# Retiming the closing layer norm, the HGRN-to-output-projection handover, the first shared-key piece and the attention tail

A Trainium2 kernel in raw Bass, reviewed for correctness before it was run.

## The reference

~~~python
import math
import jax, jax.numpy as jnp
from jax import lax
import numpy as np
D_MODEL = 1024
BATCH = 1
SEQ = 256
DEPTH = 2
N_A_LAYERS = DEPTH // 2
N_B_LAYERS = DEPTH - N_A_LAYERS
HGRN_HEADS = 8
HGRN_DK = D_MODEL // HGRN_HEADS
HGRN_DV = D_MODEL // HGRN_HEADS
HGRN_CHUNK = 64
DIFF_HEADS = 8
DIFF_DH = D_MODEL // (2 * DIFF_HEADS)
DIFF_DV = 2 * DIFF_DH
Q_BLOCK = 128
N_EXPERTS = 16
N_GROUPS = 4
EXPERTS_PER_GROUP = N_EXPERTS // N_GROUPS
TOP_K = 2
D_EXPERT = 512
MOE_BLOCK = 128
DEEPNORM_ALPHA = (2.0 * DEPTH) ** 0.25
DEEPNORM_BETA = (8.0 * DEPTH) ** -0.25
LN_EPS = 1e-5
RMS_EPS = 1e-6
kernel_name = "yoco_hgrn2_diffattn_grouped_moe"
def layer_norm(x, g, b):
    xf = x.astype(jnp.float32)
    mu = jnp.mean(xf, axis=-1, keepdims=True)
    var = jnp.mean(jnp.square(xf - mu), axis=-1, keepdims=True)
    return ((xf - mu) * lax.rsqrt(var + LN_EPS) * g + b).astype(x.dtype)
def rms_norm(xf, g):
    return xf * lax.rsqrt(jnp.mean(jnp.square(xf), axis=-1, keepdims=True) + RMS_EPS) * g
def hgrn2_mixer(x, w_in, lb, norm_g, w_out):
    B, S, _ = x.shape
    H, DK, DV, C = HGRN_HEADS, HGRN_DK, HGRN_DV, HGRN_CHUNK
    f32 = jnp.float32
    proj = jnp.einsum('bsd,de->bse', x, w_in)
    q, fl, v, g = jnp.split(proj, 4, axis=-1)
    f = lb + (1.0 - lb) * jax.nn.sigmoid(fl.astype(f32))
    log_f = jnp.log(f)
    k = 1.0 - f
    def to_chunks(t):
        return t.astype(f32).reshape(B, S // C, C, H, t.shape[-1] // H).transpose(1, 0, 3, 2, 4)
    causal = jnp.tril(jnp.ones((C, C), dtype=bool))
    def step(state, inp):
        qc, kc, vc, lfc = inp
        b = jnp.cumsum(lfc, axis=2)
        ref = b[:, :, C // 2 - 1:C // 2, :]
        scores = jnp.einsum('bhtd,bhsd->bhts', qc * jnp.exp(b - ref), kc * jnp.exp(ref - b))
        scores = jnp.where(causal, scores, 0.0)
        o = (jnp.einsum('bhts,bhsv->bhtv', scores, vc)
             + jnp.einsum('bhtd,bhdv->bhtv', qc * jnp.exp(b), state))
        b_last = b[:, :, -1:, :]
        new_state = (jnp.exp(b_last)[:, :, 0, :, None] * state
                     + jnp.einsum('bhsd,bhsv->bhdv', kc * jnp.exp(b_last - b), vc))
        return new_state, o
    state0 = jnp.zeros((B, H, DK, DV), f32)
    _, o = lax.scan(step, state0, (to_chunks(q), to_chunks(k), to_chunks(v), to_chunks(log_f)))
    o = o.transpose(1, 0, 3, 2, 4).reshape(B, S, H, DV)
    o = rms_norm(o, norm_g).reshape(B, S, H * DV) * jax.nn.sigmoid(g.astype(f32))
    return jnp.einsum('bse,ed->bsd', o.astype(x.dtype), w_out)
def shared_kv(x, kv_w):
    B, S, _ = x.shape
    kv = jnp.einsum('bsd,de->bse', x, kv_w)
    kpart, vpart = jnp.split(kv, [2 * DIFF_HEADS * DIFF_DH], axis=-1)
    k = kpart.reshape(B, S, DIFF_HEADS, 2, DIFF_DH).transpose(0, 2, 3, 1, 4)
    v = vpart.reshape(B, S, DIFF_HEADS, DIFF_DV).transpose(0, 2, 1, 3)
    return k, v
def diff_attention(x, k, v, w_q, lam, subln_g, w_out, lambda_init):
    B, S, _ = x.shape
    H, DH, DV = DIFF_HEADS, DIFF_DH, DIFF_DV
    NB = S // Q_BLOCK
    q = jnp.einsum('bsd,de->bse', x, w_q).reshape(B, S, H, 2, DH).transpose(0, 2, 3, 1, 4)
    q = q * (DH ** -0.5)
    lamf = lam.astype(jnp.float32)
    lam_val = (jnp.exp(jnp.sum(lamf[0] * lamf[1])) - jnp.exp(jnp.sum(lamf[2] * lamf[3]))
               + lambda_init)
    q_blocks = q.reshape(B, H, 2, NB, Q_BLOCK, DH).transpose(3, 0, 1, 2, 4, 5)
    kpos = jnp.arange(S)
    def attend(inp):
        qb, bi = inp
        qpos = bi * Q_BLOCK + jnp.arange(Q_BLOCK)
        s = jnp.einsum('bhcqd,bhckd->bhcqk', qb, k).astype(jnp.float32)
        s = jnp.where(kpos[None, :] <= qpos[:, None], s, -jnp.inf)
        p = jax.nn.softmax(s, axis=-1)
        a = p[:, :, 0] - lam_val * p[:, :, 1]
        return jnp.einsum('bhqk,bhkv->bhqv', a.astype(v.dtype), v)
    o = lax.map(attend, (q_blocks, jnp.arange(NB)))
    o = o.transpose(1, 0, 3, 2, 4).reshape(B, S, H, DV).astype(jnp.float32)
    o = rms_norm(o, subln_g) * (1.0 - lambda_init)
    return jnp.einsum('bse,ed->bsd', o.reshape(B, S, H * DV).astype(x.dtype), w_out)
def moe_ffn(x, router_w, router_b, w_gate, w_up, w_down):
    B, S, D = x.shape
    NB = S // MOE_BLOCK
    xb = x.reshape(B, NB, MOE_BLOCK, D).transpose(1, 0, 2, 3).reshape(NB, B * MOE_BLOCK, D)
    expert_group = jnp.arange(N_EXPERTS) // EXPERTS_PER_GROUP
    def block(xt):
        probs = jax.nn.softmax((xt @ router_w).astype(jnp.float32), axis=-1)
        sel = probs + router_b
        gscore = lax.top_k(sel.reshape(-1, N_GROUPS, EXPERTS_PER_GROUP), TOP_K)[0].sum(-1)
        gbest = jnp.argmax(gscore, axis=-1)
        in_group = expert_group[None, :] == gbest[:, None]
        _, idx = lax.top_k(jnp.where(in_group, sel, -jnp.inf), TOP_K)
        gates = jnp.take_along_axis(probs, idx, axis=-1)
        gates = gates / jnp.sum(gates, axis=-1, keepdims=True)
        comb = jnp.sum(jax.nn.one_hot(idx, N_EXPERTS, dtype=jnp.float32) * gates[..., None], axis=1)
        h = (jax.nn.silu(jnp.einsum('td,edf->tef', xt, w_gate))
             * jnp.einsum('td,edf->tef', xt, w_up))
        h = h * comb[:, :, None].astype(h.dtype)
        return jnp.einsum('tef,efd->td', h, w_down)
    y = lax.map(block, xb)
    return y.reshape(NB, B, MOE_BLOCK, D).transpose(1, 0, 2, 3).reshape(B, S, D)
def setup_inputs(seed: int = 0) -> dict:
    key = jax.random.key(seed)
    ks = jax.random.split(key, 20)
    D = D_MODEL
    nrm = jax.random.normal
    f32 = jnp.float32
    d_a = HGRN_HEADS * HGRN_DK
    d_bq = 2 * DIFF_HEADS * DIFF_DH
    d_bv = DIFF_HEADS * DIFF_DV
    return {
        "x": nrm(ks[0], (BATCH, SEQ, D), f32),
        "a_w_in": nrm(ks[1], (N_A_LAYERS, D, 4 * d_a), f32) * D ** -0.5,
        "a_lb": nrm(ks[2], (N_A_LAYERS + 1, d_a), f32) * 0.1,
        "a_norm_g": 1.0 + 0.02 * nrm(ks[3], (N_A_LAYERS, HGRN_HEADS, HGRN_DV), f32),
        "a_w_out": nrm(ks[4], (N_A_LAYERS, d_a, D), f32) * d_a ** -0.5 * DEEPNORM_BETA,
        "kv_w": nrm(ks[5], (D, d_bq + d_bv), f32) * D ** -0.5,
        "b_w_q": nrm(ks[6], (N_B_LAYERS, D, d_bq), f32) * D ** -0.5,
        "b_lam": nrm(ks[7], (N_B_LAYERS, 4, DIFF_DH), f32) * 0.1,
        "b_subln_g": 1.0 + 0.02 * nrm(ks[8], (N_B_LAYERS, DIFF_DV), f32),
        "b_w_out": nrm(ks[9], (N_B_LAYERS, d_bv, D), f32) * d_bv ** -0.5 * DEEPNORM_BETA,
        "ln1_g": 1.0 + 0.02 * nrm(ks[10], (DEPTH, D), f32),
        "ln1_b": 0.02 * nrm(ks[11], (DEPTH, D), f32),
        "ln2_g": 1.0 + 0.02 * nrm(ks[12], (DEPTH, D), f32),
        "ln2_b": 0.02 * nrm(ks[13], (DEPTH, D), f32),
        "router_w": nrm(ks[14], (D, N_EXPERTS), f32) * D ** -0.5,
        "router_b": 0.01 * nrm(ks[15], (N_EXPERTS,), f32),
        "moe_w_gate": nrm(ks[16], (DEPTH, N_EXPERTS, D, D_EXPERT), f32) * D ** -0.5,
        "moe_w_up": nrm(ks[17], (DEPTH, N_EXPERTS, D, D_EXPERT), f32) * D ** -0.5,
        "moe_w_down": nrm(ks[18], (DEPTH, N_EXPERTS, D_EXPERT, D), f32) * D_EXPERT ** -0.5 * DEEPNORM_BETA,
    }
def reference(x, a_w_in, a_lb, a_norm_g, a_w_out, kv_w, b_w_q, b_lam, b_subln_g, b_w_out,
              ln1_g, ln1_b, ln2_g, ln2_b, router_w, router_b, moe_w_gate, moe_w_up, moe_w_down):
    lb_all = jnp.cumsum(jax.nn.softmax(a_lb.astype(jnp.float32), axis=0), axis=0)
    k_sh, v_sh = None, None
    for l in range(DEPTH):
        if l < N_A_LAYERS:
            mix = hgrn2_mixer(x, a_w_in[l], lb_all[l], a_norm_g[l], a_w_out[l])
        else:
            if l == N_A_LAYERS:
                k_sh, v_sh = shared_kv(x, kv_w)
            j = l - N_A_LAYERS
            lambda_init = 0.8 - 0.6 * math.exp(-0.3 * l)
            mix = diff_attention(x, k_sh, v_sh, b_w_q[j], b_lam[j], b_subln_g[j], b_w_out[j],
                                 lambda_init)
        x = layer_norm(DEEPNORM_ALPHA * x + mix, ln1_g[l], ln1_b[l])
        ffn = moe_ffn(x, router_w, router_b, moe_w_gate[l], moe_w_up[l], moe_w_down[l])
        x = layer_norm(DEEPNORM_ALPHA * x + ffn, ln2_g[l], ln2_b[l])
    return x
_drawn_inputs = setup_inputs
def setup_inputs(seed=0):
    import zlib
    import numpy as np
    out = dict(_drawn_inputs(seed))
    spreads = {}
    factors = {'a_norm_g': 4.729, 'b_subln_g': 5.101}
    for name, (base, spread) in spreads.items():
        noise = np.random.default_rng([zlib.crc32(name.encode()), seed]).standard_normal(out[name].shape)
        drawn = base * np.exp(spread * noise) if base else spread * noise
        out[name] = __import__('jax').numpy.asarray(drawn.astype(out[name].dtype))
    for name, factor in factors.items():
        out[name] = (out[name] * factor).astype(out[name].dtype)
    return out
~~~

## The kernel before

This version passed the check below.

Parts that the change does not touch are left out, as marked.

~~~python
import itertools
import math
from contextlib import ExitStack
import concourse.bass as bass
from concourse import mybir
F32 = mybir.dt.float32
F32R = mybir.dt.float32r
BF16 = mybir.dt.bfloat16
I32 = mybir.dt.int32
ALU = mybir.AluOpType
ACT = mybir.ActivationFunctionType
AX = mybir.AxisListType
P = 128
D = 1024
T = 256
TT = T // P
KT = D // P
LAYERS = 2
HEADS = 8
CHUNK = 64
DH = 64
E = 16
GROUPS = 4
F = 512
FT = F // P
SLOTS = 64
PAIRS = E // 2
COLS = 512
CHUNK_SIZE = KT // 2 * COLS
SHARE = 32
ALPHA = (2.0 * LAYERS) ** 0.25
LAMBDA_INIT = 0.8 - 0.6 * math.exp(-0.3 * 1)
LN_EPS = 1e-5
RMS_EPS = 1e-6
BIG = 1e30
TINY = 1e-37
SCALE = DH ** -0.5
SMALL = 8 * 16
ROUTER = 7 * 16
LOG_EXP = "natural_log_exp_and_others"
(F0, F1, V0, V1, Q0, Q1, G0, G1, AO0, AO1, K0, BQ0, K1, BQ1, BV0, BV1, BO0, BO1) = range(18)
COLUMNS = (F0, F1, Q0, Q1, K0, BQ0, K1, BQ1)
PIECES = ([(n, part) for n in range(F0, G1 + 1) for part in range(2)]
          + [(AO0, 0), (AO1, 0), (AO0, 1), (AO1, 1)]
          + [(n, part) for n in range(K0, BV1 + 1) for part in range(2)]
          + [(BO0, 0), (BO1, 0), (BO0, 1), (BO1, 1)])
A_PIECES = PIECES.index((K0, 0))
HALF_K = KT // 2
RING = 12
CHUNKS = 12
HI = 3
SPARE = 4
TWICE = 8
LAST = COLS + 64
ROUNDS = 8
FIRST_CHUNK = (A_PIECES, len(PIECES))
GATE, UP, DOWN = range(3)
BANK_A, BANK_B, BANK_C, BANK_D = 4, 5, 6, 7
TURN_BANKS = (BANK_C, BANK_D, 0, 1)
def chunk_of(matrix, part, e):
    return 4 * matrix + 2 * part + e
def piece_slot(i):
    return i % RING
def chunk_slot(layer, c):
    return (FIRST_CHUNK[layer] + c) % RING
def build(nc, ins, out):
    ctx = ExitStack()
    with ctx:
        def sb(name, shape, dt=F32):
            return ctx.enter_context(nc.sbuf_tensor(name, shape, dt))
        def sem(name):
            return ctx.enter_context(nc.semaphore(name))
        with nc.sbuf_tensor("ring_lo0", [P, RING // 2, HALF_K, COLS], F32R) as ring_lo0, \
                nc.sbuf_tensor("ring_lo1", [P, RING // 2, HALF_K, COLS], F32R) as ring_lo1, \
                nc.sbuf_tensor("w_hi", [P, HI, HALF_K, COLS], F32R) as w_hi, \
                nc.sbuf_tensor("x_hi", [P, KT, T], F32R) as x_hi:
            pass
        K = 256
        with nc.sbuf_tensor("before_tail", [P, (RING + SPARE) * CHUNK_SIZE], F32R), \
                nc.sbuf_tensor("tail", [P, CHUNK_SIZE + 54 * K], F32) as tail:
# ... lines 81 to 88 left out
        with nc.sbuf_tensor("rounded", [P, 54 * K], F32R) as rounded:
# ... lines 90 to 92 left out
        with nc.sbuf_tensor("x_lo", [P, KT, T], F32R) as x_lo:
# ... lines 94 to 102 left out
        with nc.sbuf_tensor("early_r", [P, 4 * K], F32R) as early_r:
# ... lines 104 to 111 left out
        ROWS_IN = 25 + 8 * KT
# ... lines 113 to 153 left out
        TURNED = 6
# ... lines 155 to 175 left out
        LATE = (CHUNK_SIZE, CHUNK_SIZE + 46 * K, 0, CHUNK_SIZE + 38 * K)
# ... lines 177 to 211 left out
        ps = ctx.enter_context(nc.psum_tensor("ps", [P, 8, COLS], F32))
# ... lines 213 to 364 left out
        def ln_col(i, bias, k):
# ... lines 366 to 369 left out
            return pcol[:, col:col + 1]
        def loads_before(slot_, piece, layers):
            count = sum(piece_slot(i) == slot_ for i in range(piece))
            for layer in range(layers):
# ... lines 374 to 393 left out
        def multiplied(i):
            n, part = PIECES[i]
            return (proj_ready, 2 * n + 2) if part else (half_done, n + 1)
        def chunk_read(number, matrix, part):
            if matrix == DOWN:
                return (yd_ps if part else down_half), number
            return (up_ps if matrix == UP else gate_ps), 2 * number - 1 + part
        GATHERS = PAIRS + 1
# ... lines 402 to 411 left out
        def _(sp):
# ... lines 413 to 419 left out
            ROWS = HALF_K * P
# ... lines 421 to 501 left out
            BOTH = (0, 1)
            NEXT_GATES = ((GATE, 0, BOTH), (GATE, 1, BOTH))
            NEXT_UPS = ((UP, 0, BOTH), (UP, 1, BOTH))
            DOWNS = ((DOWN, 0, BOTH), (DOWN, 1, BOTH))
            for layer in range(LAYERS):
# ... lines 507 to 542 left out
                def load_ln():
                    for j, name in enumerate(("ln2_g", "ln2_b")):
                        row = ins[name][layer:layer + 1, :]
                        sp.dma_start(ln2_gb[:, j, :], row.broadcast_to([P, D])).then_inc(ln_in, 16)
                if layer == 0:
                    for i in range(A_PIECES, len(PIECES)):
# ... lines 549 to 571 left out
        def _(pool):
# ... lines 573 to 614 left out
            def affine(i):
                ln_gb = ln2_gb if i % 2 else ln1_gb
                pool.wait_ge(ln_in, 32 * (i + 1))
                if i % 2 == 0:
# ... lines 619 to 621 left out
                    for t in range(TT):
                        pool.tensor_scalar(x[:, t, :], x[:, t, :], mv[:, t, 0:1], rs[:, 2, t:t + 1],
                                           ALU.subtract, ALU.mult).then_inc(xn_step, 1)
                    pool.wait_ge(xn_step, TT * (i // 2 + 1))
                for j, op in enumerate((ALU.mult, ALU.add)):
# ... lines 627 to 631 left out
            for layer in range(LAYERS):
# ... lines 633 to 659 left out
                step(pool.tensor_copy(xr_hi, x[:, :, :]))
                pool.tensor_tensor(xr_lo, x[:, :, :], xr_hi.bitcast(F32), ALU.subtract).then_inc(xs_ready, 1)
                if layer == 0:
                    pool.wait_ge(tp_ready, 4 * 2 + 4)
# ... lines 664 to 668 left out
            step(pool.tensor_tensor(last_cols, last_cols, ln2_gb[:, 0, LAST:D], ALU.mult))
            pool.tensor_tensor(last_cols, last_cols, ln2_gb[:, 1, LAST:D], ALU.add).then_inc(x_final_pool, 1)
        @block.scalar
        def _(act):
            act.wait_ge(consts_ready, 1)
            nc.scalar.activation(rs[:, 4, 0:1], ones[:, 0:1], ACT.Copy).then_inc(act_step, 1)
            def high(i):
# ... lines 676 to 678 left out
                if i == 0:
                    nc.scalar.activation(w_hi[:, 0, 2:4, :], ring[:, 0, 2:4, :], ACT.Copy).then_inc(hi_ready, 1)
                    return
                nc.scalar.activation(w_hi[:, i % HI, :, :].rearrange("p k n -> p (k n)"),
                                     ring[:, piece_slot(i), :, :].rearrange("p k n -> p (k n)"),
                                     ACT.Copy).then_inc(hi_ready, 1)
            def take(n, j, dst, sem_done, func=ACT.Copy):
                act.wait_ge(proj_ready, 2 * n + j + 1)
                nc.scalar.activation(dst, ps[:, 4 + 2 * (n % 2) + j, :], func).then_inc(sem_done, 1)
            def rounded_and_whole(pair):
                act.wait_ge(tp_ready, 4 * 2 + pair + 1)
                for dst, ready in ((x_hi, x_hi_ready), (xT, xT_act)):
                    for j in range(2):
                        k = 2 * pair + j
                        last = nc.scalar.activation(dst[:, k, :], ps[:, TURN_BANKS[pair], j * T:(j + 1) * T], ACT.Identity,
                                                    scale=ln_col(1, 0, k), bias=ln_col(1, 1, k))
                    last.then_inc(ready, 1)
            def normalise(i):
                act.wait_ge(ln_stat, i + 1)
                for half in range(2):
                    nc.scalar.activation(x[:, 1, half * COLS:(half + 1) * COLS], ps[:, 2 + half, :], ACT.Identity,
                                         scale=rs[:, 2, 1:2], bias=rs[:, 4, 1:2]).then_inc(x_half[1], 1)
            def normalise_last():
                act.wait_ge(ln_stat, 4)
                act.wait_ge(centred, 2)
                nc.scalar.activation(x[:, 1, LAST:D], ps[:, 3, LAST - COLS:COLS], ACT.Identity, scale=rs[:, 2, 1:2],
                                     bias=rs[:, 4, 1:2]).then_inc(z_final, 1)
            def normalise_for_experts(i, t, half):
                if (t, half) == (0, 0):
                    act.wait_ge(ln_stat, i + 1)
                cols = slice(half * COLS, (half + 1) * COLS)
                nc.scalar.activation(xn[:, t, cols].rearrange("p (k n) -> p k n", k=HALF_K),
                                     x[:, t, cols].rearrange("p (n k) -> p k n", k=HALF_K), ACT.Identity,
                                     scale=rs[:, 2, t:t + 1], bias=rs[:, 4, t:t + 1]).then_inc(x_done[t], 1)
            def turned_sums(layer):
                for n in range(4):
                    act.wait_ge(z_ps, 4 * layer + n + 1)
                    t, half = divmod(n, 2)
                    nc.scalar.activation(xT[:, 4 * half:4 * half + 4, t * P:(t + 1) * P],
                                         ps[:, n, :].rearrange("p (k t) -> p k t", k=4), ACT.Copy).then_inc(z_act, 1)
            def root(i, values):
                act.wait_ge(var_ready, i + 1)
                nc.scalar.activation(values(1), values(0), ACT.Ln).then_inc(ln_step, 1)
                act.wait_ge(ln_step, i + 1)
                nc.scalar.activation(values(1), values(1), ACT.Exp, scale=-0.5).then_inc(root_ready, 1)
            def half_values(half):
                return lambda r: rs[:, r, :].rearrange("p (t h) -> p t h", t=TT)[:, :, 4 * half:4 * half + 4]
            def ln_values(r):
                return rs[:, r, 0:TT]
            def heads_out(k):
# ... lines 729 to 738 left out
                nc.scalar.activation(o[:, :, 2 * hp * P:(2 * hp + 2) * P].rearrange("p t (h d) -> p h t d", h=2),
                                     src, ACT.Copy).then_inc(o_ready, 1)
            def mixed_high(call, bank, scale):
                act.wait_ge(tp_ready, 4 * call + bank + 1)
                for j in range(2):
                    k = 2 * bank + j
# ... lines 745 to 794 left out
            forget_gate(3)
            nc.scalar.preload_act_table_set(LOG_EXP)
            for hp in range(4):
                log_forget(hp)
# ... lines 799 to 806 left out
            decays(2)
            high(11)
            decays(3)
            high(12)
            high(13)
            keys_turned(0)
            high(14)
            keys_turned(1)
            high(15)
            keys_turned(2)
            heads_out(0)
            high(16)
            output_gate(G0)
            keys_turned(3)
            heads_out(1)
            high(17)
            heads_out(2)
            nc.scalar.preload_act_table_set(LOG_EXP)
            root(0, half_values(0))
            high(18)
            mixed_high(1, 0, lambda k: pcol[:, 16 + k:17 + k])
            output_gate(G1)
            heads_out(3)
            nc.scalar.preload_act_table_set(LOG_EXP)
            root(1, half_values(1))
            high(19)
            mixed_high(1, 2, lambda k: pcol[:, 16 + k:17 + k])
            def moe(layer):
                def overflow():
                    count = act.value_load(rounds[0:1, 0:1], min_val=1, max_val=ROUNDS)
                    with act.If(count > 1):
                        with act.Fori(1, count, 1):
                            act.wait_ge(orows_c_ps, done)
                            nc.scalar.activation(by_k(o_rows[:, 0:COLS]), from_rows(ps[:, BANK_C, :]),
                                                 ACT.Copy).then_inc(orows_act, 1)
                            act.wait_ge(oxc_ps, done)
# ... lines 843 to 1003 left out
        def _(dve):
            V = nc.vector
# ... lines 1006 to 1010 left out
            def low(i):
                dve.wait_ge(hi_ready, i + 1)
                V.tensor_tensor(low_part(i), ring[:, piece_slot(i), :, :], w_hi[:, i % HI, :, :].bitcast(F32), ALU.subtract
                                ).then_inc(lo_ready, 1)
# ... lines 1015 to 1017 left out
            def rounded_and_whole(pair):
                dve.wait_ge(tp_ready, 4 * 2 + pair + 1)
                for dst, ready in ((x_hi, x_hi_dve), (xT, xT_dve)):
                    for j in range(2):
                        k = 2 * pair + j
# ... lines 1023 to 1025 left out
            def rstd(i, values):
# ... lines 1027 to 1030 left out
                return V.scalar_tensor_tensor(y, t, 1.5, first, ALU.add, ALU.mult)
            def half_values(half):
                return lambda r: rs[:, r, :].rearrange("p (t h) -> p t h", t=TT)[:, :, 4 * half:4 * half + 4]
            def ln_values(r):
                return rs[:, r, 0:TT]
            def layer_norm(i, rt_call, final=False):
                dve.wait_ge(stats_ready, 2 * TT * (i + 1))
                for t in range(TT):
                    last = V.bn_aggr(mv[:, t, :], stats[:, t, :, :].rearrange("p a b -> p (a b)"))
                step(last)
                V.tensor_scalar(rs[:, 0, 0:TT].unsqueeze(2), mv[:, :, 1:2], LN_EPS, None, ALU.add).then_inc(var_ready, 1)
                if i % 2 == 0:
                    dve.wait_ge(parts_ps, TT * (i // 2) + 1)
                    V.tensor_copy(lgT[:, 0, :], ps[:, BANK_A, 0:P]).then_inc(parts_dve, 1)
                if final:
                    dve.wait_ge(ln_in, 32 * (i + 1))
                    for t, cols, bank in ((0, slice(0, COLS), ps[:, 0, :]), (1, slice(COLS, LAST), ps[:, 3, 0:LAST - COLS])):
                        V.scalar_tensor_tensor(x[:, t, cols], bank, mv[:, t, 0:1], ln2_gb[:, 0, cols],
                                               ALU.subtract, ALU.mult).then_inc(centred, 1)
                step(rstd(rt_call, ln_values))
                V.scalar_tensor_tensor(rs[:, 4, 0:TT].unsqueeze(2), mv[:, :, 0:1], -1.0, rs[:, 2, 0:TT].unsqueeze(2),
                                       ALU.mult, ALU.mult).then_inc(ln_stat, 1)
                if final:
                    for t, half, end in ((0, 1, D), (1, 0, LAST)):
                        cols = slice(half * COLS, (half + 1) * COLS)
                        V.scalar_tensor_tensor(x[:, t, cols], ps[:, 2 * t + half, :], mv[:, t, 0:1], ln2_gb[:, 0, cols],
                                               ALU.subtract, ALU.mult).then_inc(centred, 1)
                        dve.wait_ge(centred, 3 + t)
                        cols = slice(0, end)
                        V.scalar_tensor_tensor(x[:, t, cols], x[:, t, cols], rs[:, 2, t:t + 1], ln2_gb[:, 1, cols],
                                               ALU.mult, ALU.add).then_inc(x_final, 1)
                elif i % 2:
                    for half in range(2):
                        V.tensor_scalar(x[:, 0, half * COLS:(half + 1) * COLS], ps[:, half, :], mv[:, 0, 0:1],
                                        rs[:, 2, 0:1], ALU.subtract, ALU.mult).then_inc(x_half[0], 1)
            added = [0]
            def add_residual(t, half, addend):
                cols = x[:, t, half * COLS:(half + 1) * COLS]
                added[0] += 1
                V.scalar_tensor_tensor(cols, cols, ALPHA, addend, ALU.mult, ALU.add).then_inc(res_done, 1)
            def moments(t, half, count):
                dve.wait_ge(res_done, count)
                V.bn_stats(stats[:, t, half, :], x[:, t, half * COLS:(half + 1) * COLS]).then_inc(stats_ready, 1)
# ... lines 1074 to 1088 left out
            for half, bank in enumerate((1, 3)):
                dve.wait_ge(tp_ready, bank + 1)
                V.tensor_copy(x_hi[:, 2 * bank:2 * bank + 2, :].rearrange("p k t -> p (k t)"), ps[:, bank, :]
                              ).then_inc(x_hi_dve, 1)
                dve.wait_ge(x_hi_ready, half + 1)
                dve.wait_ge(x_hi_dve, half + 1)
                ks = slice(4 * half, 4 * half + 4)
                V.tensor_tensor(x_lo[:, ks, :].rearrange("p (b k) t -> p b (k t)", b=2), ps[:, 2 * half:2 * half + 2, :],
# ... lines 1097 to 1112 left out
            step(V.tensor_tensor(lb[:, 0:8], a0, rs[:, 0, 0:8], ALU.subtract))
            V.tensor_tensor(lb[:, 8:16], a1, rs[:, 0, 0:8], ALU.subtract).then_inc(pcol_ready, 1)
            low(3)
            dve.wait_ge(lam_exp_ready, 1)
# ... lines 1117 to 1135 left out
            def decay_sums(hp):
# ... lines 1137 to 1143 left out
                V.tensor_tensor(chunks_of(hk[:, hp, :]), bc[:, :, CHUNK - 1:CHUNK].to_broadcast([P, 8, CHUNK]), bc,
                                ALU.subtract).then_inc(d_ready, 1)
            def queries(hp):
                n, j = Q0 + hp // 2, hp % 2
# ... lines 1148 to 1160 left out
                V.tensor_tensor(qb[:, :, 3 * CHUNK:4 * CHUNK], qb[:, :, 3 * CHUNK:4 * CHUNK],
                                elast[:, hp, :, 1:2].to_broadcast([P, 2, CHUNK]), ALU.mult).then_inc(q_ready, 1)
            def scores_masked(hp):
                dve.wait_ge(sc_ready, hp + 1)
                V.copy_predicated(scm[:, hp % 2, :].rearrange("p (u t) -> p u t", t=P),
                                  causal[:, :].unsqueeze(1).to_broadcast([P, 4, P]),
                                  ps[:, 0, :].rearrange("p (u t) -> p u t", t=P)).then_inc(scm_ready, 1)
            def state_out(hp):
                dve.wait_ge(st_ps, hp + 1)
                V.tensor_copy(state[:, :, :].rearrange("p h d -> p (h d)"), ps[:, 2, 0:2 * P]).then_inc(st_ready, 1)
            def rms(i, half, pairs):
                dve.wait_ge(o_ready, pairs)
                values = half_values(half)
                squares = ss[:, :].rearrange("p (t h) -> p t h", t=TT)[:, :, 4 * half:4 * half + 4]
                V.tensor_scalar(values(0), squares, 1.0 / P, RMS_EPS, ALU.mult, ALU.add).then_inc(var_ready, 1)
                step(rstd(i, values))
            def gated(half):
                dve.wait_ge(g_ready, 2 * half + 2)
                for t in range(TT):
# ... lines 1180 to 1185 left out
            def scaled(half):
                for t in range(TT):
                    oh = o[:, t, half * COLS:(half + 1) * COLS].rearrange("p (h d) -> p h d", h=4)
                    V.tensor_tensor(oh, oh, half_values(half)(2)[:, t, :].unsqueeze(2).to_broadcast([P, 4, P]),
                                    ALU.mult).then_inc(o_done[t], 1)
            def mixed(call, number, half, scale):
                bank = 2 * half + 1
                dve.wait_ge(tp_ready, 4 * call + bank + 1)
                for j in range(2):
                    k = 2 * bank + j
                    last = V.tensor_scalar(y_hi[:, k, :], ps[:, bank, j * T:(j + 1) * T], scale(k), None, ALU.mult)
                last.then_inc(x_hi_dve, 1)
                dve.wait_ge(x_hi_dve, 2 * number + half + 1)
                dve.wait_ge(x_hi_ready, (2 if call == 1 else 6) + half + 1)
                for k in range(4 * half, 4 * half + 4):
                    last = V.scalar_tensor_tensor(y_lo[:, k, :], ps[:, k // 2, (k % 2) * T:(k % 2 + 1) * T], scale(k),
                                                  y_hi[:, k, :].bitcast(F32), ALU.mult, ALU.subtract)
                last.then_inc(x_lo_ready, 1)
            low(4)
# ... lines 1205 to 1208 left out
            forget(2)
            forget(3)
            low(7)
            take(V0, 1, v[:, 1, 0:COLS], v_dve)
            decay_sums(0)
            low(8)
            decay_sums(1)
            low(9)
            decay_sums(2)
            low(10)
            take(V1, 1, v[:, 1, COLS:D], v_dve)
            queries(0)
            decay_sums(3)
            low(11)
            queries(1)
            low(12)
            scores_masked(0)
            low(13)
            low(14)
            state_out(0)
            queries(2)
            scores_masked(1)
            queries(3)
            low(15)
            scores_masked(2)
            state_out(1)
            low(16)
            scores_masked(3)
            state_out(2)
            low(17)
            state_out(3)
            rms(0, 0, 2)
            gated(0)
            mixed(1, 1, 0, lambda k: pcol[:, 16 + k:17 + k])
            dve.wait_ge(sums_ps, 1)
            V.reduce_sum(router_sums[:, :, :, :].rearrange("p l b e -> p (l b e)"),
                         ps[:, 2, :].rearrange("p (k n) -> p n k", k=KT), axis=AX.X).then_inc(sums_ready, 1)
            low(18)
            rms(1, 1, 4)
            gated(1)
            mixed(1, 1, 1, lambda k: pcol[:, 16 + k:17 + k])
            low(19)
            residual_projections(AO0)
            layer_norm(0, 2)
            def pick_first():
                V.tensor_tensor(pick[:, :, 4:8, :].rearrange("p t (e h) s -> p t e (h s)", e=2),
                                iota[:, 0:SLOTS].unsqueeze(1).unsqueeze(1).to_broadcast([P, TT, 2, SLOTS]),
                                of_pair(slot, 0).unsqueeze(3).to_broadcast([P, TT, 2, SLOTS]),
# ... lines 1257 to 1262 left out
            def share_out():
                def quarter(ap, q):
                    return ap[:, :, 0:4 * PAIRS].rearrange("p t (i q) -> p t i q", q=4)[:, :, :, q]
                firsts, seconds = slice(0, PAIRS), slice(PAIRS, E)
                shared = second_f[:, 0:PAIRS].unsqueeze(1).to_broadcast([P, TT, PAIRS])
                by = [rt[:, 6 + j, 0:TT * PAIRS].rearrange("p (t i) -> p t i", t=TT) for j in range(2)]
                V.scalar_tensor_tensor(by[0], slot[:, :, seconds], -float(SHARE), slot[:, :, firsts], ALU.add, ALU.subtract)
                step(V.tensor_tensor(by[1], gate[:, :, seconds], gate[:, :, firsts], ALU.subtract))
                V.tensor_copy(quarter(slot_of, 1), slot[:, :, firsts])
# ... lines 1272 to 1281 left out
            def route(layer):
                N = TT * E
# ... lines 1284 to 1307 left out
                NG = TT * GROUPS
# ... lines 1309 to 1358 left out
                V.tensor_copy(round_e, expert_f)
                V.tensor_tensor(round_c, nth, before_f, ALU.subtract).then_inc(slots_ready, 1)
                dve.wait_ge(slots_ready, layer + 1)
            def moe(layer):
                def overflow():
                    count = dve.value_load(rounds[0:1, 0:1], min_val=1, max_val=ROUNDS)
                    with dve.If(count > 1):
                        with dve.Fori(1, count, 1) as r:
# ... lines 1367 to 1389 left out
                            dve.wait_ge(ogslot_ready, done)
                            V.tensor_scalar(o_put[:, :], ps[:, BANK_C, 0:T], 0.0, None, ALU.is_gt).then_inc(oput_done, 1)
                            dve.wait_ge(oy_ps, done)
                            V.tensor_scalar(o_ys[SLOTS:P, :], ps[SLOTS:P, BANK_A, :], o_gslot[SLOTS:P, 0:1], None,
# ... lines 1394 to 1403 left out
                dve.wait_ge(xr_ready, 2 * layer + 1)
                V.tensor_tensor(xr_lo, xn, xr_hi.bitcast(F32), ALU.subtract).then_inc(xr_ready, 1)
                share_out()
                def experts(two, odd):
# ... lines 1408 to 1423 left out
                    for part, bank in ((0, BANK_C), (1, BANK_D)):
                        cols = slice(part * COLS, (part + 1) * COLS)
                        dve.wait_ge(ys_act, 2 * ((PAIRS + 1) * layer + i + 1) + part + 1)
                        V.scalar_tensor_tensor(ys_lo[:, cols], ps[:, bank, :], gslot[:, 0:1],
                                               ys_hi[:, cols].bitcast(F32), ALU.mult, ALU.subtract).then_inc(ys_dve, 1)
                with dve.Fori(0, PAIRS // 2, 1) as two:
                    experts(two, 0)
# ... lines 1431 to 1454 left out
            def score_maxima(h):
# ... lines 1456 to 1458 left out
                step(V.reduce_max(amx[:, u, 2:4], ps[:, 0:2, P:3 * P], axis=AX.X))
                V.tensor_scalar(amx[:, u, :], amx[:, u, :], -SCALE, None, ALU.mult).then_inc(s_ready, 1)
            def weights(h):
                u = h % 2
# ... lines 1463 to 1532 left out
        def _(pe):
            mm = nc.tensor.matmul
            def turn(src, t, k, bank=None):
                first = (k % 2) * T + t * P
                return nc.tensor.transpose(ps[:, k // 2 if bank is None else bank, first:first + P],
                                           src[:, t, k * P:(k + 1) * P], ident[:, :])
            def turn_normed():
                for half in range(2):
                    for t in range(TT):
                        pe.wait_ge(x_half[t], half + 1)
                        for k in range(HALF_K * half, HALF_K * (half + 1)):
                            last = turn(x, t, k, TURN_BANKS[k // 2])
                            if t == 1 and k % 2:
                                last.then_inc(tp_ready, 1)
            def turn_half(half, value):
                for t in range(TT):
                    pe.wait_ge(o_done[t], value)
                    for k in range(4 * half, 4 * half + 4):
                        last = turn(o, t, k)
                        if t == 1 and k % 2:
                            last.then_inc(tp_ready, 1)
            def nothing(bank, cols=COLS):
# ... lines 1555 to 1557 left out
                zeros = zeros16[:, :].bitcast(F32)
                mm(ps[0:SLOTS, bank, :], zeros, zeros.unsqueeze(1).to_broadcast([P, COLS // SLOTS, SLOTS]),
                   start=True, stop=True)
            def piece(i, after=()):
                n, part = PIECES[i]
                call = 0 if n < AO0 else 1 if n < K0 else 2 if n < BO0 else 3
                his, los = (y_hi, y_lo) if call in (1, 3) else (x_hi, x_lo)
                hi, lo = w_hi[:, i % HI, :, :], low_part(i)
                if i == 0:
                    pe.wait_ge(w_first, 1)
                else:
                    pe.wait_ge(hi_ready, i + 1)
                first_of_half = PIECES[i] in ((F0, 0), (F0, 1), (AO0, 0), (AO0, 1), (K0, 0), (K0, 1), (BO0, 0), (BO0, 1))
                if first_of_half:
                    pe.wait_ge(x_hi_ready, 2 * call + part + 1)
                    pe.wait_ge(x_hi_dve, 2 * call + part + 1)
                for number, (w, xs) in enumerate(((hi, his), (hi, los), (lo, his))):
                    if number == 1 and first_of_half:
                        pe.wait_ge(x_lo_ready, 2 * call + part + 1)
                    if number == 2:
                        pe.wait_ge(lo_ready, i + 1)
                    if i == number == 0:
                        for ks in (range(2), range(2, HALF_K)):
                            if ks.start:
                                pe.wait_ge(hi_ready, 1)
                            for j, c, k in itertools.product(range(2), range(2), ks):
                                mm(ps[:, 4 + j, c * T:(c + 1) * T], w[:, k, (2 * j + c) * P:(2 * j + c + 1) * P], xs[:, k, :],
                                   start=c == 0 and k == 0, stop=k == HALF_K - 1, skip_group_check=True)
                    for j in range(0 if i == number == 0 else 2):
                        bank = 4 + 2 * (n % 2) + j
                        if number == part == 0 and n >= V0 and n not in (K0, BQ0):
                            pe.wait_ge(*taken[n - 2, j])
                        opens, closes = number == 0 and part == 0, number == 2 and part == 1
                        if n in COLUMNS:
                            for c in range(2):
                                for k in range(HALF_K):
                                    first = (2 * j + c) * P
                                    last = mm(ps[:, bank, c * T:(c + 1) * T], w[:, k, first:first + P],
                                              xs[:, HALF_K * part + k, :], start=opens and c == 0 and k == 0,
                                              stop=closes and k == HALF_K - 1, skip_group_check=True)
                        else:
                            for k in range(HALF_K):
                                last = mm(ps[:, bank, :], xs[:, HALF_K * part + k, j * P:(j + 1) * P], w[:, k, :],
                                          start=opens and k == 0, stop=closes and k == HALF_K - 1, skip_group_check=True)
                        if closes:
                            last.then_inc(proj_ready, 1)
                    if number < len(after) and after[number]:
                        after[number]()
                if part == 0:
                    last.then_inc(half_done, 1)
            def turn_input(half):
                pe.wait_ge(x_in[half], 16)
                for t in range(TT):
                    for k in range(HALF_K * half, HALF_K * (half + 1)):
                        last = turn(x, t, k)
                        if t == 1 and k % 2:
                            last.then_inc(tp_ready, 1)
            pe.wait_ge(zeros_ready, 1)
# ... lines 1616 to 1654 left out
            def outputs(hp):
# ... lines 1656 to 1668 left out
                last.then_inc(o_ps, 1)
            piece(0, (lambda: turn_input(1),))
            piece(1)
            piece(2)
            pe.wait_ge(small_in, SMALL)
            nc.tensor.transpose(ps[:, 0, 0:ROWS_IN], prow[:, :], ident[0:ROWS_IN, 0:ROWS_IN]).then_inc(pcol_ready, 1)
            for i in range(3, 11):
                piece(i)
            scores(0)
            piece(11)
            states(0)
            scores(1)
            piece(12)
            outputs(0)
            states(1)
            scores(2)
            piece(13)
            outputs(1)
            states(2)
            scores(3)
            piece(14)
            outputs(2)
            states(3)
            piece(15)
            outputs(3)
            turn_half(0, 1)
            pe.wait_ge(scaled_ready, 2 * LAYERS)
            pe.wait_ge(st_ready, 4)
            mm(ps[:, 2, :], ones[:, :], scaled_router[:, :, :, :, :].rearrange("p k l b e -> p (k l b e)"),
               start=True, stop=True).then_inc(sums_ps, 1)
            piece(16)
            def turn_second():
                pe.wait_ge(sums_ready, 1)
                turn_half(1, 2)
            piece(17, (None, turn_second))
            piece(18)
            piece(19)
            def moe(layer):
                pe.wait_ge(consts_ready, 4)
                for t in range(TT):
                    pe.wait_ge(res_done, 4 * layer + 3 + t)
# ... lines 1710 to 1714 left out
                for t in range(TT):
                    for k in range(KT):
                        if k % 4 == 0:
                            pe.wait_ge(z_act, 4 * layer + 2 * t + k // 4 + 1)
                        rows = slice(2 * E * (k % 4), 2 * E * (k % 4 + 1))
                        last = mm(ps[rows, BANK_A + t, 0:P], scaled_router[:, k, layer, :, :].rearrange("p b e -> p (b e)"),
                                  xT[:, k, t * P:(t + 1) * P], start=k < 4, stop=k >= 4)
# ... lines 1722 to 1731 left out
                N = TT * E
# ... lines 1733 to 1772 left out
                def into_hidden(bank, two, odd, matrix, ends, who):
                    for part in range(2):
# ... lines 1775 to 1785 left out
                        last.then_inc(ends, 1)
                def out_of_hidden(two, odd, part, who, bank_d_free=None):
                    arrived(two, odd, DOWN, part)
                    for cols, bank in enumerate((BANK_C, BANK_D)):
# ... lines 1790 to 1938 left out
            turn_normed()
            def attention_scores(h):
                if h == 0:
                    pe.wait_ge(kq_act, 2)
# ... lines 1943 to 1964 left out
            def attention_out(h):
# ... lines 1966 to 1978 left out
                if u:
                    last.then_inc(o_ps, 1)
            def attend(scores=None, turns=(), outs=()):
                def between():
                    if scores is not None:
                        attention_scores(scores)
                    for h in turns:
                        attention_turn(h)
                    for h in outs:
                        attention_out(h)
                return between
            for _ in range(6):
                nothing(BANK_A, COLS // 2)
            for i in range(20, 24):
                piece(i)
            piece(24, (attend(0),))
            for h in range(1, 6):
                piece(24 + h, (attend(h, (h - 1,)),))
            def mix_first():
                attention_turn(6)
                pe.wait_ge(p_ready, HEADS)
                turn_half(0, 3)
            def outs_and_scores():
                attention_out(2)
                attention_out(3)
                attention_scores(7)
            piece(30, (attend(6, (5,)), attend(None, (), (0, 1)), outs_and_scores))
            piece(31, (None, mix_first))
            piece(32, (attend(None, (7,), (4, 5)), None, attend(None, (), (6, 7))))
            piece(33, (None, lambda: turn_half(1, 4)))
            piece(34)
            piece(35)
            moe(1)
def kernel(**inputs):
    import numpy as _np
    import concourse.bacc as _bacc
    from concourse import mybir as _mybir
    from concourse.bass_utils import run_bass_kernel_spmd as _run
    nc = _bacc.Bacc("TRN2", target_bir_lowering=False, num_devices=1, dynamic_dma_scratch_size=1024)
    arrays, aps = {}, {}
    for name, a in inputs.items():
        a = _np.ascontiguousarray(a)
        arrays[f"in_{name}"] = a
        aps[name] = nc.dram_tensor(f"in_{name}", a.shape, _mybir.dt.from_np(a.dtype), kind="ExternalInput").ap()
    out = nc.dram_tensor("out", (1, T, D), _mybir.dt.float32, kind="ExternalOutput").ap()
# ... lines 2024 to 2027 left out
~~~

## The change

The change trims idle time at several engine handovers. In the last layer norm the split between VectorE and ScalarE moves from column 576 to 672, and VectorE takes its share of the second token tile in one centring instruction across two PSUM banks. In the HGRN mixer the first half of the heads is normalised, transposed and rounded earlier, inside piece 15. The first key piece starts on the half of `x_hi` that ScalarE supplies before VectorE's half is ready, and some attention scores and outputs move earlier.

~~~diff
--- before.py
+++ after.py
@@ -50,9 +50,9 @@
 CHUNKS = 12
 HI = 3
 SPARE = 4
 TWICE = 8
-LAST = COLS + 64
+LAST = COLS + COLS // 4 + 32
 ROUNDS = 8
 FIRST_CHUNK = (A_PIECES, len(PIECES))
 GATE, UP, DOWN = range(3)
 BANK_A, BANK_B, BANK_C, BANK_D = 4, 5, 6, 7
@@ -699,9 +699,8 @@
                     nc.scalar.activation(x[:, 1, half * COLS:(half + 1) * COLS], ps[:, 2 + half, :], ACT.Identity,
                                          scale=rs[:, 2, 1:2], bias=rs[:, 4, 1:2]).then_inc(x_half[1], 1)
             def normalise_last():
                 act.wait_ge(ln_stat, 4)
-                act.wait_ge(centred, 2)
                 nc.scalar.activation(x[:, 1, LAST:D], ps[:, 3, LAST - COLS:COLS], ACT.Identity, scale=rs[:, 2, 1:2],
                                      bias=rs[:, 4, 1:2]).then_inc(z_final, 1)
             def normalise_for_experts(i, t, half):
                 if (t, half) == (0, 0):
@@ -818,14 +817,14 @@
             high(16)
             output_gate(G0)
             keys_turned(3)
             heads_out(1)
+            nc.scalar.preload_act_table_set(LOG_EXP)
+            root(0, half_values(0))
             high(17)
             heads_out(2)
-            nc.scalar.preload_act_table_set(LOG_EXP)
-            root(0, half_values(0))
+            mixed_high(1, 0, lambda k: pcol[:, 16 + k:17 + k])
             high(18)
-            mixed_high(1, 0, lambda k: pcol[:, 16 + k:17 + k])
             output_gate(G1)
             heads_out(3)
             nc.scalar.preload_act_table_set(LOG_EXP)
             root(1, half_values(1))
@@ -1043,20 +1042,19 @@
                     dve.wait_ge(parts_ps, TT * (i // 2) + 1)
                     V.tensor_copy(lgT[:, 0, :], ps[:, BANK_A, 0:P]).then_inc(parts_dve, 1)
                 if final:
                     dve.wait_ge(ln_in, 32 * (i + 1))
-                    for t, cols, bank in ((0, slice(0, COLS), ps[:, 0, :]), (1, slice(COLS, LAST), ps[:, 3, 0:LAST - COLS])):
-                        V.scalar_tensor_tensor(x[:, t, cols], bank, mv[:, t, 0:1], ln2_gb[:, 0, cols],
-                                               ALU.subtract, ALU.mult).then_inc(centred, 1)
+                    V.scalar_tensor_tensor(x[:, 0, 0:COLS], ps[:, 0, :], mv[:, 0, 0:1], ln2_gb[:, 0, 0:COLS],
+                                           ALU.subtract, ALU.mult).then_inc(centred, 1)
                 step(rstd(rt_call, ln_values))
                 V.scalar_tensor_tensor(rs[:, 4, 0:TT].unsqueeze(2), mv[:, :, 0:1], -1.0, rs[:, 2, 0:TT].unsqueeze(2),
                                        ALU.mult, ALU.mult).then_inc(ln_stat, 1)
                 if final:
-                    for t, half, end in ((0, 1, D), (1, 0, LAST)):
-                        cols = slice(half * COLS, (half + 1) * COLS)
-                        V.scalar_tensor_tensor(x[:, t, cols], ps[:, 2 * t + half, :], mv[:, t, 0:1], ln2_gb[:, 0, cols],
+                    for t, first, end in ((0, COLS, D), (1, 0, LAST)):
+                        bank = ps[:, 2 * t:2 * t + 2, :].rearrange("p b n -> p (b n)")
+                        V.scalar_tensor_tensor(x[:, t, first:end], bank[:, first:end], mv[:, t, 0:1], ln2_gb[:, 0, first:end],
                                                ALU.subtract, ALU.mult).then_inc(centred, 1)
-                        dve.wait_ge(centred, 3 + t)
+                        dve.wait_ge(centred, 2 + t)
                         cols = slice(0, end)
                         V.scalar_tensor_tensor(x[:, t, cols], x[:, t, cols], rs[:, 2, t:t + 1], ln2_gb[:, 1, cols],
                                                ALU.mult, ALU.add).then_inc(x_final, 1)
                 elif i % 2:
@@ -1220,10 +1218,10 @@
             queries(0)
             decay_sums(3)
             low(11)
             queries(1)
+            scores_masked(0)
             low(12)
-            scores_masked(0)
             low(13)
             low(14)
             state_out(0)
             queries(2)
@@ -1234,12 +1232,12 @@
             state_out(1)
             low(16)
             scores_masked(3)
             state_out(2)
+            rms(0, 0, 2)
+            gated(0)
             low(17)
             state_out(3)
-            rms(0, 0, 2)
-            gated(0)
             mixed(1, 1, 0, lambda k: pcol[:, 16 + k:17 + k])
             dve.wait_ge(sums_ps, 1)
             V.reduce_sum(router_sums[:, :, :, :].rearrange("p l b e -> p (l b e)"),
                          ps[:, 2, :].rearrange("p (k n) -> p n k", k=KT), axis=AX.X).then_inc(sums_ready, 1)
@@ -1569,22 +1567,24 @@
                     pe.wait_ge(hi_ready, i + 1)
                 first_of_half = PIECES[i] in ((F0, 0), (F0, 1), (AO0, 0), (AO0, 1), (K0, 0), (K0, 1), (BO0, 0), (BO0, 1))
                 if first_of_half:
                     pe.wait_ge(x_hi_ready, 2 * call + part + 1)
-                    pe.wait_ge(x_hi_dve, 2 * call + part + 1)
+                    if i != A_PIECES:
+                        pe.wait_ge(x_hi_dve, 2 * call + part + 1)
                 for number, (w, xs) in enumerate(((hi, his), (hi, los), (lo, his))):
                     if number == 1 and first_of_half:
                         pe.wait_ge(x_lo_ready, 2 * call + part + 1)
                     if number == 2:
                         pe.wait_ge(lo_ready, i + 1)
-                    if i == number == 0:
+                    by_halves = number == 0 and i in (0, A_PIECES)
+                    if by_halves:
                         for ks in (range(2), range(2, HALF_K)):
                             if ks.start:
-                                pe.wait_ge(hi_ready, 1)
+                                pe.wait_ge(*((hi_ready, 1) if i == 0 else (x_hi_dve, 2 * call + part + 1)))
                             for j, c, k in itertools.product(range(2), range(2), ks):
                                 mm(ps[:, 4 + j, c * T:(c + 1) * T], w[:, k, (2 * j + c) * P:(2 * j + c + 1) * P], xs[:, k, :],
                                    start=c == 0 and k == 0, stop=k == HALF_K - 1, skip_group_check=True)
-                    for j in range(0 if i == number == 0 else 2):
+                    for j in range(0 if by_halves else 2):
                         bank = 4 + 2 * (n % 2) + j
                         if number == part == 0 and n >= V0 and n not in (K0, BQ0):
                             pe.wait_ge(*taken[n - 2, j])
                         opens, closes = number == 0 and part == 0, number == 2 and part == 1
@@ -1688,11 +1688,10 @@
             scores(3)
             piece(14)
             outputs(2)
             states(3)
-            piece(15)
+            piece(15, (None, lambda: turn_half(0, 1)))
             outputs(3)
-            turn_half(0, 1)
             pe.wait_ge(scaled_ready, 2 * LAYERS)
             pe.wait_ge(st_ready, 4)
             mm(ps[:, 2, :], ones[:, :], scaled_router[:, :, :, :, :].rearrange("p k l b e -> p (k l b e)"),
                start=True, stop=True).then_inc(sums_ps, 1)
@@ -1998,14 +1997,14 @@
                 attention_turn(6)
                 pe.wait_ge(p_ready, HEADS)
                 turn_half(0, 3)
             def outs_and_scores():
+                attention_scores(7)
                 attention_out(2)
                 attention_out(3)
-                attention_scores(7)
             piece(30, (attend(6, (5,)), attend(None, (), (0, 1)), outs_and_scores))
             piece(31, (None, mix_first))
-            piece(32, (attend(None, (7,), (4, 5)), None, attend(None, (), (6, 7))))
+            piece(32, (attend(None, (7,), (4, 5)), attend(None, (), (6, 7))))
             piece(33, (None, lambda: turn_half(1, 4)))
             piece(34)
             piece(35)
             moe(1)
~~~

## The check

The check is the build for the chip, then a run in the instruction-level simulator with its race detector on. The run must end, and the outputs must be finite and agree with the reference within bounds. The ways it can end:

A. it passes
B. a data race: two accesses to the same memory (SBUF, PSUM or DRAM) that nothing orders, a PSUM bank conflict among them
C. a semaphore race: a wait that different increments can meet, or an increment or clear that is not ordered with a wait and can change what the wait sees
D. deadlock or hang: instructions wait on each other for ever, whether the build finds the cycle, the simulator stops, or the run times out
E. NaN or inf turns up in an output or on the way
F. wrong values: finite, but they differ from the reference by more than the check allows
G. a read of memory that was never written or still holds another tile's data, or an access out of bounds
H. the build refuses the kernel: no space, an operand or instruction that the hardware rules do not allow, or a check of the builder such as low-precision accumulation
I. the chip stops the program with an error

## The review, before the run

**Final layer norm: the place that deserves the least trust.** `LAST` is now 672.
- ScalarE's `normalise_last` reads `ps[:, 3, LAST - COLS:COLS]`, which is bank 3, columns 160:512. It now waits only for `ln_stat` 4.
- VectorE's t=1 step reads `bank[:, 0:672]` over banks 2 and 3, so it covers bank 3, columns 0:160. It comes after the `ln_stat` increment.
- The waits VectorE passes between the two are `centred` 2 and, later, 3. Both are its own increments.
- `z_final` is raised by ScalarE, but VectorE does not wait for it in this branch.

So two engines read all 128 partitions of bank 3 and nothing orders them. Before the change, VectorE read its 64 columns of bank 3 ahead of `ln_stat`. ScalarE also waited for `centred` 2, and VectorE's later t=1 read touched bank 2 only.

The columns and the `x` destinations are disjoint. The Trainium skill's PSUM page counts reads against reads on one bank and quadrant as a collision, and says to guard by bank rather than by address.

In time they probably miss each other. ScalarE streams 352 columns while VectorE first does 512 and then 1024. That is timing, not order. A detector that works from semaphores and applies the bank rule to reads will report it. One that needs a write, or overlap in time, will not.

**Counts in that block.** `centred` is raised once early, then once per t, giving 2 and 3. `dve.wait_ge(centred, 2 + t)` matches. The slices 512:1024 and 0:672 have matching shapes, and only one tensor input is in PSUM.

**HGRN handover, liveness.**
- ScalarE's `root(0)` waits for `rms(0, 0, 2)`, which needs `heads_out(0)` and `heads_out(1)`, both earlier on ScalarE.
- VectorE's preceding `low(16)`, `scores_masked(3)` and `state_out(2)` need `high(16)` and PE work issued after piece 13.
- `turn_half(0, 1)` inside piece 15 needs `gated(0)`, hence G0, complete after piece 13.
- `mixed_high(1, 0)` needs `tp_ready` 5 from that turn.

No cycle appears.

**HGRN handover, banks and buffers.** The turn writes banks 0 and 1 before `outputs(3)`.
- Bank 0 was last read by `scores_masked(3)`, which is ahead of `gated(0)` on VectorE. The kernel already relies on in-order completion, for example one `step(last)` covering two `bn_aggr`.
- `heads_out(2)` now follows `root(0)`, so its source must not be bank 1. Bank 3 fits the attention schedule, but the line is left out.
- `y_hi` and `y_lo` can now be written while piece 15 still multiplies `lo` by `x_hi`, and before `outputs(3)`. An alias there would also race. The allocation is left out, but the existing `mix_first` in piece 31 has a similar placement.

**`scores_masked(0)` before `low(12)`.** `scores(0)` precedes piece 11 on PE and needs neither. Safe.

**Piece 20 by halves.**
- `A_PIECES` is 20 and K0 is 10, so the banks are 4 and 5, matching `4 + j`.
- Call 2, part 0 waits for `x_hi_ready` 5, then `x_hi_dve` 5 before k=2,3. This assumes ScalarE rounds pair 0 and VectorE pair 1, as in the other calls.
- `start` is set once per bank, so the c=1 columns overwrite cleared bits.
- K0 had no `taken` wait before, and `half_done` still rides on the third product.

**Attention tail.** Scores 7 need scores 6 consumed. Outputs 6 and 7 now precede `half_done` of piece 32. A hang could come if ScalarE ran `high(35)` before the second-last heads copy, or put `heads_out` ahead of the exponentials of head 6. Neither is likely, but that code is left out.

**Numerics and space.** The arithmetic is unchanged apart from which engine normalises columns 576:672. No tensor is added.

Chances: A 0.37, B 0.49, C 0.02, D 0.06, E 0.01, F 0.03, G 0.01, H 0.01, I 0.00.

Forecast: B

## The result

The version failed with a data race.

~~~text
PsumBankConflict: PSUM bank conflict (core 0): DVE READ(ps) and the earlier Activation READ(ps) both use PSUM bank 3, partitions 0-31, and nothing orders them: the earlier instruction is Activation instruction #343 and engine DVE is only synchronized with Activation instructions through #342. Two engines may not access one 2048-byte PSUM bank within the same 32-partition quadrant at the same time, reads included and whether or not their bytes overlap (here partitions 0-127 on Activation and 0-127 on DVE): the bank is one single-ported RAM per partition and the hardware does not arbitrate. On trn2 the NEFF runs to completion and NRT reports TRAINIUM_NC_ERROR_TYPE_PSUM_COLLISION (NRT_EXEC_COMPLETED_WITH_ERR, code 1004), a colliding read can return corrupted data and a colliding Activation or DVE write is mostly dropped; measured for every pairing of a PE write, an Activation read or write and a DVE read or write in one block, clean across quadrants and across banks. Order the two with a semaphore wait, or put them on different banks. (neuron-cc's scheduler fences such pairs, in a pass concourse does not run; Tile serializes the accesses to each PSUM bank.)
Prior Instruction I-1377 : ACT Activation wait:S[ln_stat]>=4 out=[dt.float32@x_sb_set+1696:[[2048, 128], [1, 352]]] in=[dt.float32@ps_set+1696:[[4096, 128], [1, 352]], dt.float32@rs_set+65:[[80, 128], [1, 1]], dt.float32@rs_set+33:[[80, 128], [1, 1]], 0] func=ActivationFunctionType.Identity  update:S[z_final]++1
Current Instruction I-2464 : DVE TensorScalarPtr out=[dt.float32@x_sb_set+1024:[[2048, 128], [1, 672]]] in=[dt.float32@ps_set+1024:[[4096, 128], [1, 672]], dt.float32@mv_set+2:[[4, 128], [1, 1]], dt.float32@scratch_set:[[13824, 128], [1, 672]]] op0=AluOpType.subtract reverse0=False op1=AluOpType.mult reverse1=False apply_transpose=False is_tensor_scalar_addr=False is_scalar_tensor_tensor=True is_tensor_tensor_scan=False negate_second_output=False  update:S[centred]++1
~~~

## The repair

A later version passed the same check. Against the failing version:

~~~diff
--- before.py
+++ after.py
@@ -1044,18 +1044,20 @@
                 if final:
                     dve.wait_ge(ln_in, 32 * (i + 1))
                     V.scalar_tensor_tensor(x[:, 0, 0:COLS], ps[:, 0, :], mv[:, 0, 0:1], ln2_gb[:, 0, 0:COLS],
                                            ALU.subtract, ALU.mult).then_inc(centred, 1)
                 step(rstd(rt_call, ln_values))
                 V.scalar_tensor_tensor(rs[:, 4, 0:TT].unsqueeze(2), mv[:, :, 0:1], -1.0, rs[:, 2, 0:TT].unsqueeze(2),
                                        ALU.mult, ALU.mult).then_inc(ln_stat, 1)
                 if final:
                     for t, first, end in ((0, COLS, D), (1, 0, LAST)):
+                        if t == 1:
+                            dve.wait_ge(z_final, 1)
                         bank = ps[:, 2 * t:2 * t + 2, :].rearrange("p b n -> p (b n)")
                         V.scalar_tensor_tensor(x[:, t, first:end], bank[:, first:end], mv[:, t, 0:1], ln2_gb[:, 0, first:end],
                                                ALU.subtract, ALU.mult).then_inc(centred, 1)
                         dve.wait_ge(centred, 2 + t)
                         cols = slice(0, end)
                         V.scalar_tensor_tensor(x[:, t, cols], x[:, t, cols], rs[:, 2, t:t + 1], ln2_gb[:, 1, cols],
                                                ALU.mult, ALU.add).then_inc(x_final, 1)
                 elif i % 2:
                     for half in range(2):
~~~

## Why

**The two reads.** The fault is in the closing layer norm, where ScalarE and VectorE divide the second token tile between them at column `LAST`. The change sets `LAST = COLS + COLS // 4 + 32`, which is 512 + 128 + 32 = 672.

ScalarE's `normalise_last` reads `ps[:, 3, LAST - COLS:COLS]`, columns 160 to 511 of bank 3. The message shows this as `ps_set+1696` with 352 elements. Bank 3 starts at element 1536, and 1536 + 160 = 1696.

VectorE's centring step at t=1 now reads `bank[:, first:end]` with `first, end = 0, LAST` over banks 2 and 3. The message shows `ps_set+1024` with 672 elements. Bank 2 supplies 512 of them and bank 3 supplies columns 0 to 159. Both reads therefore use bank 3 on partitions 0-127, with disjoint bytes.

**What should have ordered them.** On VectorE the code order is:
1. the increment of `ln_stat`;
2. the t=0 centring, which raises `centred` to 2;
3. `dve.wait_ge(centred, 2 + t)` with t=0, then the t=0 scaling;
4. the t=1 centring, which reads bank 3.

On ScalarE, `normalise_last` waits for `ln_stat` 4 and then reads bank 3. That wait places ScalarE's read after VectorE's increment. It does not place that read before or after VectorE's t=1 read.

The only wait VectorE passes between its increment and the t=1 read is on `centred`, which VectorE itself raises. It therefore learns of no Activation instruction later than #342, and `normalise_last` is #343. That is what the message reports.

**Why the old version passed.** VectorE's 64 columns of bank 3 were read before `ln_stat`. ScalarE also held at `act.wait_ge(centred, 2)`, which those early reads satisfied. VectorE's later t=1 step read bank 2 alone.

The change moved the bank 3 read behind `ln_stat` and dropped ScalarE's wait. Keeping the old wait at value 2 would not have helped, because in the new count `centred` 2 is raised by the t=0 step. The t=1 step raises it to 3.

**The repair.** Before the t=1 centring it adds `dve.wait_ge(z_final, 1)`. In the code shown, only `normalise_last` raises `z_final`, on the instruction that reads bank 3. VectorE's t=1 step therefore reads bank 3 after that ScalarE read has finished.

This is a real order and not a silenced check. It closes no cycle: ScalarE needs `ln_stat` 4, and VectorE raises that before it reaches the new wait. The cost is that VectorE may stand idle there, but the t=0 steps come first and cover some of the time.

The repair consists of that wait alone. The moved HGRN steps, the halved first key piece and the reordered attention tail stay as they were and pass the same check, so they have no part in this failure.

**Not settled.** The wait that synchronises VectorE through Activation instruction #342 is in lines left out. It is probably the wait on the root inside `rstd`. Letting ScalarE wait for `centred` 3 instead would order the pair the other way round (not run).

## On a chip

It could do harm: the Trainium skill's page "PSUM — Partial Sum Buffer" reports that overlapping ScalarE and VectorE reads of one bank and quadrant raise a collision error on trn2 even at disjoint columns, mostly with wrong data in the readers. Here only timing keeps the two apart, since VectorE first does 512 and then 1024 columns while ScalarE reads 352, so they may usually miss each other; no run on a chip is shown.

## The review in hindsight

The review named the cause and the right letter. The deciding step was to turn `LAST` into bank 3 column ranges for both engines, and then to list the waits VectorE passes between the `ln_stat` increment and the t=1 read. It found only VectorE's own `centred`, and noted that `z_final` "is raised by ScalarE, but VectorE does not wait for it in this branch". The repair adds exactly that wait.

It also treated disjoint columns as no defence and likely separation in time as no order, and the message bears out both. What held its confidence down was whether the detector applies the bank rule to two reads, and whether it needs overlap in time; the message reports two reads, and its ground is that nothing orders them. The step that decided the forecast has one small slip: it lists the wait for `centred` 3 among the waits between the two, but that wait stands after the t=1 read, which leaves the conclusion unchanged. It could have added that restoring the deleted wait at its old value would not have ordered the pair.

## What to carry to other kernels

When a column split between two engines moves, recompute for each PSUM access which 2 KiB bank it falls in, and look for a semaphore between engines that share a bank, even if both only read and their columns are disjoint. A wait on a counter that only the waiting engine raises tells that engine nothing new about another engine's progress. When a wait is deleted or a read is moved across a signal, check what the old pair ordered and whether the counter's values still mean the same instructions.
